# A change to a kernel

A Trainium2 kernel in raw Bass. Each change is traced through the code before it is run; then its result is given, and at the end why.

## The inputs

From the reference program:

~~~python
D_MODEL = 1024
BATCH = 1
SEQ = 256
DEPTH = 1
N_META = 16
CHUNK = 128
PAD = CHUNK - N_META
CONF_WIDTH = D_MODEL
CONF_KERNEL = 31
SSM_INNER = 2 * D_MODEL
SSM_HEAD_DIM = 64
SSM_HEADS = SSM_INNER // SSM_HEAD_DIM
SSM_GROUPS = 4
SSM_STATE = 128
SSM_CONV = 7
XBC_WIDTH = SSM_INNER + 2 * SSM_GROUPS * SSM_STATE
N_BRANCHES = 2
N_EXPERTS = 16
CAPACITY_FACTOR = 2
EXPERT_FF = 2 * D_MODEL
OFF_CONF = 0
OFF_Z = OFF_CONF + 2 * CONF_WIDTH
OFF_XBC = OFF_Z + SSM_INNER
OFF_DT = OFF_XBC + XBC_WIDTH
OFF_GATE = OFF_DT + 2 * SSM_HEADS
IN_WIDTH = OFF_GATE + N_BRANCHES * D_MODEL
EPS = 1e-6
GLA_HEADS = 4
GLA_DK = 64
GLA_DV = 128
GLA_GATE_RANK = 16
GLA_GATE_TEMP = 16.0
GLA_CHUNK = 64
SWA_HEADS = 8
SWA_KV_HEADS = 2
SWA_HEAD_DIM = 64
SWA_WINDOW = 128
SWA_BLOCK = 128
PEER_HEADS = 8
PEER_N_KEYS = 128
PEER_N_EXPERTS = PEER_N_KEYS * PEER_N_KEYS
PEER_QUERY_DIM = 256
PEER_TOPK = 16
PEER_TOKEN_BLOCK = 128
RMS_EPS = 1e-6
GLA_QK_WIDTH = GLA_HEADS * GLA_DK
def setup_inputs(seed=0):
    out = dict(first_inputs(seed))
    for name, value in second_inputs(seed + 1).items():
        if name != "x":
            out[name + "_2"] = value
    return out
def setup_inputs(seed=0):
    import zlib
    import numpy as np
    out = dict(_drawn_inputs(seed))
    spreads = {}
    factors = {'b_conf_dw': 3.736,
     'conf_ln_g': 6.147,
     'conf_ln_b': 6.094,
     'b_ssm_conv': 3.054,
     'ssm_d': 6.537,
     'w_ssm_norm': 4.605,
     'w_norm_ffn': 3.852,
     'norm1_g_2': 7.273,
     'norm2_g_2': 64.0,
     'b_gla_alpha_2': 8.0,
     'gla_norm_g_2': 24.645,
     'swa_sinks_2': 40.28,
     'swa_norm_g_2': 64.0,
     'final_g_2': 8.111}
    for name, (base, spread) in spreads.items():
        noise = np.random.default_rng([zlib.crc32(name.encode()), seed]).standard_normal(out[name].shape)
        drawn = base * np.exp(spread * noise) if base else spread * noise
        out[name] = __import__('jax').numpy.asarray(drawn.astype(out[name].dtype))
    for name, factor in factors.items():
        out[name] = (out[name] * factor).astype(out[name].dtype)
    return out
~~~

## The kernel

This version passes the check below. Parts that the changes do not touch are left out, as marked.

~~~python
from contextlib import ExitStack
import concourse.bass as bass
from concourse import mybir
P = 128
F32 = mybir.dt.float32
F32R = mybir.dt.float32r
U32 = mybir.dt.uint32
ACT = mybir.ActivationFunctionType
ALU = mybir.AluOpType
AX_X = mybir.AxisListType.X
D = 1024
KT = D // P
SEQ = 256
META = 16
T = META + SEQ
TT = ((0, 128), (128, 128), (256, T - 256))
EPS = 1e-6
CONF_TAPS = 31
CONF_PAD = CONF_TAPS // 2
# ... lines 20 to 24 left out
GROUPS = 4
# ... lines 26 to 32 left out
EXPERTS = 16
CAP = 2 * T // EXPERTS
FF = 2 * D
FT = FF // P
FIRST = 1
RING = 4
SLOT = 4096
# ... lines 40 to 50 left out
        self.sem, self.n = sem, 0
# ... lines 52 to 55 left out
    def link(self, eng, ins):
        self.step(ins)
        eng.wait_ge(self.sem, self.n)
# ... lines 59 to 64 left out
        self.freed = {}
# ... lines 66 to 75 left out
    def load(self, sp, i):
        if i >= RING:
            sp.wait_ge(*self.freed[i - RING])
        self.fetch(sp, i)
# ... lines 80 to 94 left out
    neg, exp, w_out, log_out = (s.sem(f"{name}_{k}") for k in ("neg", "exp", "w", "log"))
# ... lines 96 to 120 left out
SCANS = (FWD, BWD)
SCAN_COLS = [sum(n for _, n, _ in scan) for scan in SCANS]
DECAYS = 3
SCAN_ALL = sum(SCAN_COLS)
# ... lines 125 to 127 left out
ADA_AT = 288
# ... lines 129 to 164 left out
def mixer(nc, s):
    w, ps = s.t1, s.ps
    tiles, ada = plan_mixer(s)
    pos = {(kind, m): t for t, (kind, m, _, _) in enumerate(tiles)}
# ... lines 169 to 191 left out
        w.freed[unit] = (ada_done, k + 1)
# ... lines 193 to 213 left out
    with nc.Block() as block:
        @block.gpsimd
        def _(pool):
# ... lines 217 to 225 left out
            pool.affine_select(out=s.since[:, :, :], in_=s.since[:, :, :], compare_op=ALU.is_ge, fill=0.0,
                               base=0, pattern=[[P, len(TT)], [-1, T]], channel_multiplier=1).then_inc(masks, 1)
# ... lines 228 to 235 left out
        def _(sp):
# ... lines 237 to 240 left out
            before = {tiles[pos["ssm", m]][2]: m + 1 for m in range(1, 3)}
            for i in range(len(w.units)):
                w.load(sp, i)
                if i == ada[-1] + RING:
                    sp.wait_ge(ada_out, 1 + HALVES - 8)
                    for q in range(4):
                        sp.dma_start(s.mod48[q // 2:48:2, 64 * (q % 2):64 * (q % 2) + 64], s.modrow[32 * q:32 * q + 1, :, :])\
# ... lines 248 to 268 stand in the diff
            def convolve(padded, out, ms, taps, bias, n_taps, done):
                for j in range(n_taps):
                    for m in ms:
                        tap = taps[:, m * n_taps + j:m * n_taps + j + 1]
                        src = padded[:, m, j:j + T]
                        if j == 0:
                            ins = dve.tensor_scalar(out[:, m, :], src, tap, bias[:, m:m + 1], ALU.mult, ALU.add)
                        else:
                            dve.wait_ge(s.dve.sem, s.dve.n - (len(ms) - 1))
# ... lines 278 to 283 left out
                    if j == n_taps - 2:
                        dve.wait_ge(s.dve.sem, s.dve.n)
# ... lines 286 to 290 left out
            def conv_conf():
                for half in range(2):
# ... lines 293 to 296 left out
                    part = s.cpad[:, 4 * half:4 * half + 4, CONF_PAD:CONF_PAD + T]
# ... lines 298 to 459 left out
            for m in range(KT):
# ... lines 461 to 467 left out
                dve.tensor_tensor(s.u[:, m, :], s.u[:, m, :], s.gates[:, KT + m, :], ALU.add).then_inc(evac_d, 1)
# ... lines 469 to 482 left out
            link(dve.tensor_tensor(s.mod[:, :], ps[:, 3, 0:48], s.col("ada_b"), ALU.add))
            for m in range(KT):
                t = pos["out", m]
                dve.wait_ge(tiled, t + 1)
                dve.tensor_tensor(s.h[:, m, :], s.h[:, m, :], ps[:, t % 2, 0:T], ALU.add).then_inc(evac_d, 1)
                if m + 2 < KT:
                    lower_weights(parts_of[pos["out", m + 2]][0])
# ... lines 490 to 496 stand in the diff
                if t >= 2:
                    pe.wait_ge(*evac[t - 2])
                bank = ps[:, t % 2, :]
                if kind == "dt":
                    for j, (t0, n) in enumerate(TT):
                        for k in range(KT):
                            last = pe.matmul(bank[0:n, j * 64:j * 64 + 64], s.u[:, k, t0:t0 + n], wt[:, k, :],
                                             start=k == 0, stop=k == KT - 1)
                elif kind in ("sum", "var"):
                    pe.wait_ge(*((conf_done, KT) if kind == "sum" else (centred2, 1)))
                    src = s.conf if kind == "sum" else lngrid
                    for k in range(KT):
                        last = pe.matmul(bank[:, 0:T], s.ones[:, :], src[:, k, :], start=k == 0, stop=k == KT - 1)
                elif t not in parts_of:
                    for k in range(KT):
                        last = pe.matmul(bank[:, 0:T], wt[:, k, c:c + P], s.u[:, k, :], start=k == 0, stop=k == KT - 1)
                else:
                    hi, hi_sem, lo, lo_sem = {"conf": (s.conf_hi, c_hi, s.conf_lo, c_lo), "ssm": (s.y_hi, y_hi, s.y_lo, y_lo),
                                              "out": (s.m_hi, m_hi, s.u_lo, m_lo)}.get(kind, (s.u_hi_mid, u_hi, s.u_lo_mid, u_lo))
                    if t == mid[0]:
                        pe.wait_ge(u_lo, 1)
                    for n in parts_of[t]:
                        k0 = parts[n][1]
                        pe.wait_ge(w_hi, n + 1)
                        for src, sem in ((hi, hi_sem), (lo, lo_sem)):
                            for k in range(KT):
                                if m == 0 and t not in mid:
                                    pe.wait_ge(sem, k0 + k + 1)
# ... lines 525 to 530 stand in the diff
                                             start=False, stop=n == parts_of[t][-1] and k == KT - 1)
                last.then_inc(tiled, 1)
            def ada_products(k):
                wt = w.wait(pe, ada[k])
                at = 64 * k if k < 8 else ADA_AT
# ... lines 536 to 538 left out
                if k >= 8:
                    pe.wait_ge(y_out, k - 7)
# ... lines 541 to 554 left out
            def turn_sums():
                pe.wait_ge(sums, 1)
                for j, (t0, n) in enumerate(TT):
                    last = pe.matmul(ps[0:n, 3, 64 * j:64 * j + 64], s.csT[:, t0:t0 + n], s.ident[0:64, 0:64],
                                     is_transpose=True, start=True, stop=True)
# ... lines 560 to 567 left out
            def turn_x(i):
                j, q = i // 4, i % 4
                t0, n = TT[j]
# ... lines 571 to 574 left out
                for r in range(4):
                    last = pe.matmul(ps[0:n, 5 + i % 3, P * r:P * r + P], s.xbc[:, 4 * q + r, t0:t0 + n], s.ident[:, :],
                                     is_transpose=True, start=True, stop=True)
                last.then_inc(xt, 1)
            def rows(h):
# ... lines 580 to 585 left out
            def scan_pair(p):
# ... lines 587 to 589 left out
                for d in range(2):
                    for j, (t0, n) in enumerate(TT):
                        c0, width, at = SCANS[d][j]
# ... lines 593 to 598 left out
            def sum_squares(ms):
                for m in ms:
                    pe.wait_ge(squared, m + 1)
                    pe.matmul(ps[:, 7, 0:T], s.ones[:, :], s.sq[:, m % 4, :], start=m == 0, stop=m == IT - 1,
                              skip_group_check=True).then_inc(y_sum, 1)
# ... lines 604 to 655 left out
            for m in range(KT):
                proj(pos["ssm", m])
                if m == 3:
                    pe.wait_ge(ada_sent, 16 * 4)
# ... lines 660 to 680 stand in the diff
            def round_weights(n):
                act.wait_ge(*w.ready[parts[n][0]])
# ... lines 683 to 685 left out
                act.activation(upper_part(n), weights_of(n), ACT.Copy).then_inc(w_hi, 1)
# ... lines 687 to 718 left out
            def decays(h):
# ... lines 720 to 722 left out
                for d in range(2):
                    for j, (t0, n) in enumerate(TT):
                        c0, width, at = SCANS[d][j]
# ... lines 726 to 822 left out
            act.activation(s.std[:, :], ps[:, 7, 0:T], ACT.Sqrt, bias=s.eps[:, 0:1], scale=1.0 / INNER).then_inc(ystd, 1)
# ... lines 824 to 827 left out
            for m in range(KT):
                for n in parts_of[pos["ssm", m]]:
                    round_weights(n + 2)
                act.wait_ge(evac_d, KT + m + 1)
                act.activation(s.m_hi[:, m, :], s.u[:, m, :], ACT.Copy).then_inc(m_hi, 1)
            for m in range(KT):
                if m + 2 < KT:
                    round_weights(parts_of[pos["out", m + 2]][0])
                act.wait_ge(evac_d, 2 * KT + m + 1)
                act.activation(s.conf[:, m, :], s.h[:, m, :], ACT.Square).then_inc(hsq, 1)
SLOTS = EXPERTS * CAP
HALF = 64
PAIR = HALF + CAP
# ... lines 841 to 855 stand in the diff
    def source(e, u):
        if u < 8:
            rows = (s.d["w_gate"], s.d["w_up"])[u % 2][e, 256 * (u // 2):256 * (u // 2) + 256, :]
# ... lines 859 to 891 stand in the diff
            sp.wait_ge(products, 8 * e + u + 1 + FIRST)
        else:
            sp.wait_ge(down, 4 * e + u - 8 + 1 + FIRST)
# ... lines 895 to 936 stand in the diff
                                last = pe.matmul(s.ps[HALF * j:HALF * j + CAP, 2 * c + u % 2, :],
                                                 s.tokens[:, 2 * (u // 2) + k, :],
# ... lines 939 to 944 stand in the diff
                        last = pe.matmul(s.ps[:, 4, PAIR * q:PAIR * q + PAIR],
                                         s.hidden[:, c, :].rearrange("t (p q) -> t q p", q=4)[:, q, :],
                                         s.ident[0:PAIR, 0:PAIR], is_transpose=True, start=True, stop=True)
                    last.then_inc(turned, 1)
                    pe.wait_ge(turned_out, 2 * e + c + 1)
                    for j in range(2):
                        wd = arrived(pe, e, 8 + 2 * c + j)
                        for q in range(4):
                            for half in range(2):
                                last = pe.matmul(s.ps[HALF * half:HALF * half + CAP, 5, :],
                                                 s.hidden_t[:, c, q, HALF * j:HALF * j + CAP],
                                                 wd[q // 2][:, 1024 * (q % 2) + 512 * half:1024 * (q % 2) + 512 * half + 512],
# ... lines 957 to 1058 stand in the diff
            link(dve.tensor_tensor(exp[:, :, :], ps[:, 7, EXPERTS:4 * EXPERTS].rearrange("p (j e) -> p j e", j=3),
                                   s.row3[:, 0:3].unsqueeze(2).to_broadcast([P, 3, EXPERTS]), ALU.mult))
# ... lines 1061 to 1116 stand in the diff
GLA_BLOCKS = SEQ // GLA_BLOCK
KEPT = [GLA_BLOCK * b * (b + 1) // 2 for b in range(GLA_BLOCKS + 1)]
LIMIT = 80.0
QT = SEQ // P
SWA_HEADS = 8
SWA_ORDER = (0, 4, 1, 5, 2, 6, 3, 7)
def second_mixer(nc, s):
    w, ps, u0, x, m1 = s.w, s.ps, s.in2_first, s.x, s.m1
# ... lines 1125 to 1133 left out
    (squared, gains, summed, var, root, rstd, spread, scaled, normed, x_done, tiled, evac, alpha,
# ... lines 1135 to 1137 left out
     sspread, scat, out, added, x_sq, sum2, root2, rstd2, spread2, scaled2, normed2) = (s.sem(f"mix2_{k}") for k in names)
# ... lines 1139 to 1144 left out
    pos = {(kind, i): t for t, (kind, i, _) in enumerate(tiles)}
    FIRST_TILES = 5
    w.freed[U_QK] = (tiled, FIRST_TILES)
    w.freed[U_MIX] = (tiled, pos["v_swa", 0] + 1)
    w.freed[U_QS] = (tiled, pos["q_swa", 3] + 1)
    w.freed[U_V] = (tiled, pos["v", 1] + 1)
    w.freed[U_R] = (tiled, pos["r", 3] + 1)
# ... lines 1152 to 1184 left out
            def proj(t):
                kind, i, bank = tiles[t]
                before = [q for q in range(t) if tiles[q][2] == bank]
                if before:
                    pe.wait_ge(evac, before[-1] + 1)
                unit = w.wait(pe, {"k_swa": U_MIX, "q_swa": U_QS, "v": U_V, "v_swa": U_MIX, "r": U_R}[kind])
                if kind == "v":
                    for k in range(KT):
                        last = pe.matmul(ps[:, bank, :], m1[:, k, P * i:P * i + P], unit[:, k, :], start=k == 0, stop=k == KT - 1)
                elif kind == "v_swa":
                    for j in range(QT):
                        for k in range(KT):
                            last = pe.matmul(ps[:, bank, P * j:P * j + P], m1[:, k, P * j:P * j + P], unit[:, k, P + 16:2 * P + 16],
                                             start=k == 0, stop=k == KT - 1)
                else:
                    for k in range(KT):
                        last = pe.matmul(ps[:, bank, 0:SEQ], unit[:, k, P * i:P * i + P], m1[:, k, :], start=k == 0, stop=k == KT - 1)
                last.then_inc(tiled, 1)
# ... lines 1203 to 1615 left out
BATCHES = 2
TOKENS = 4
ROWS = 4
HELD = 4
LISTS_AHEAD = 48.0
LISTS_A_KEY = 1.5
SPREAD_A_KEY = 1.5
# ... lines 1623 to 1625 left out
        self.shifted, self.listed, self.hot = [], [], []
def list_work(dve, s, pace, sems):
    scores_out, shifted, exped, lists = sems
    link = lambda ins: s.dve.link(dve, ins)
# ... lines 1630 to 1723 left out
            def rest(i):
                dve.wait_ge(hi_done, i + 1)
                dve.tensor_tensor(s.row_lo[:, i % 2, :], s.rows[i % ROWS], s.row_hi[:, i % 2, :].bitcast(F32),
                                  ALU.subtract).then_inc(lo_done, 1)
# ... lines 1728 to 1803 left out
            def load(i):
                src = s.d["peer_u"][i] if i < KEYS else s.d["peer_v"][:, i - KEYS, :]
                sp.dma_start(s.rows[i % ROWS], src).then_inc(row_in[i % ROWS], 16)
# ... lines 1807 to 2006 left out
        sb = opener(stage)
# ... lines 2008 to 2021 left out
        sb = opener(stage)
# ... lines 2023 to 2039 left out
        s.held, rows = sb("held", [P, HELD, SEQ]), sb("rows", [P, 2, D])
        flat = s.u[:, :, :].rearrange("p k t -> p (k t)")
        s.rows = [rows[:, 0, :], rows[:, 1, :], flat[:, 0:D], flat[:, D:2 * D]]
# ... lines 2043 to 2050 left out
def build_program(nc, d, out):
    s = Core()
    s.nc, s.d, s.out = nc, d, out
    with ExitStack() as whole:
# ... lines 2055 to 2057 left out
        s.sem = lambda name: whole.enter_context(nc.semaphore(name))
        s.ps = whole.enter_context(nc.psum_tensor("ps", [P, 8, 512], F32))
        keep = opener(whole)
        s.dve = Chain(s.sem("dve_step"))
        s.small = keep("small", [P, SMALL_COLS])
        s.col = lambda name: s.small[:, SMALL[name][0]:SMALL[name][0] + SMALL[name][1]]
        s.ident, s.ones = keep("ident", [P, P]), keep("ones", [P, P])
        s.iota, s.row, s.eps = keep("iota", [P, T]), keep("row", [P, len(TT)]), keep("eps", [P, 1])
        s.std, s.gain, s.mod = keep("std", [P, T]), keep("gain", [P, KT]), keep("mod", [P, 48])
# ... lines 2067 to 2070 left out
        s.lists_t = keep("lists_t", [P, 3, SEQ])
# ... lines 2072 to 2075 left out
        s.w = Weights(ring, [s.sem(f"slot{i}_in") for i in range(RING)])
        s.w_router = opener(first_part)("w_router", [P, KT, EXPERTS])
        flat = s.lists_t[:, :, :].rearrange("p a b -> p (a b)")
        s.diag = [flat[:, P * k:P * k + P] if k < 6 else s.std[:, P * (k - 6):P * (k - 6) + P] for k in range(KT)]
# ... lines 2080 to 2082 left out
        s.sem = stage_sem
        s.expert_in, s.router_in = [s.sem(f"expert_in{q}") for q in range(EXPERT_RING)], s.sem("router_in")
        s.first_in = [s.sem(f"first_in{q}") for q in range(AHEAD)]
        plan_weights(s)
        s.load_expert_unit = expert_loader(s)
        with ExitStack() as early:
# ... lines 2089 to 2102 stand in the diff
                sb2 = opener(inner)
                sb2("cb_parts", [P, GROUPS, SCAN_ALL])
                flat = sb2("xpad_parts", [P, XT * (T + 2 * SSM_PAD)], F32R)
                at = 2 * SLOT - GROUPS * SCAN_ALL
                s.conf_hi = flat[:, at:at + KT * T].rearrange("p (k t) -> p k t", k=KT)
# ... lines 2108 to 2114 left out
            s.t1 = Weights(half.rearrange("p (q n) -> p q n", q=RING), [s.sem(f"column{i}_in") for i in range(RING)], first=3)
# ... lines 2116 to 2134 left out
            s.modrow = sb("modrow", [P, HALVES, 64])
            flat = s.xbc[:, IT:XT, :].rearrange("p k t -> p (k t)")
            s.xd = flat[:, 0:2 * 2 * 3 * P].rearrange("p (b d j c) -> p b d j c", b=2, d=2, j=3)
            s.mod48 = flat[0:48, 12 * P:13 * P]
            mixer(nc, s)
# ... lines 2140 to 2160 stand in the diff
        second_block(nc, s, opener, first_part)
def plan_weights(s):
    w, d = s.w, s.d
# ... lines 2164 to 2223 left out
~~~

## The check

Each version is built for the chip and then run in the instruction-level simulator with its race detector on. The run must end, and the outputs must be finite and agree with the reference within bounds. A version can fail by a data race, a semaphore race, a deadlock, NaN or inf, wrong values, a read of memory that it has not written, or a refusal by the build. The simulator fills memory that was never written with NaN and refuses most reads of bytes that still belong to an earlier tile.

## Change 1, to the kernel above

~~~diff
--- before.py
+++ after.py
@@ -248,21 +248,21 @@
                           .then_inc(ada_sent, 16)
                 if i in before:
                     sp.wait_ge(pair_done, PAIRS)
-                    s.load_expert_unit(sp, 0, AHEAD + before[i])
+                    s.load_expert_unit(sp, 0, before[i])
                 if i == tiles[pos["conf", 0]][2]:
                     sp.dma_start(s.w_router[:, :, :], s.d["w_router"].rearrange("(k p) e -> p k e", p=P)).then_inc(s.router_in, 16)
             sp.wait_ge(tiled, pos["ssm", KT - 1] + 1)
-            for u in range(AHEAD - 1):
+            s.load_expert_unit(sp, 0, 0)
+            for r in range(2):
                 for part in range(2):
-                    s.load_expert_unit(sp, 0, u, part)
-            s.load_expert_unit(sp, 0, AHEAD - 1, 0)
-            s.load_expert_unit(sp, 0, AHEAD)
+                    s.load_expert_unit(sp, 0, FIRST_ROOM + r, part)
+            s.load_expert_unit(sp, 0, FIRST_ROOM + 2, 0)
             sp.wait_ge(tiled, pos["out", 3] + 1)
-            s.load_expert_unit(sp, 0, AHEAD + 4)
+            s.load_expert_unit(sp, 0, 4)
             sp.wait_ge(tiled, pos["out", 7] + 1)
-            s.load_expert_unit(sp, 0, AHEAD - 1, 1)
-            s.load_expert_unit(sp, 0, AHEAD + 1)
-            s.load_expert_unit(sp, 0, AHEAD + 5)
+            s.load_expert_unit(sp, 0, 1)
+            s.load_expert_unit(sp, 0, 5)
+            s.load_expert_unit(sp, 0, FIRST_ROOM + 2, 1)
         @block.vector
         def _(dve):
             link = lambda ins: s.dve.link(dve, ins)
@@ -490,7 +490,7 @@
             dve.wait_ge(evac_d, 3 * KT)
         @block.tensor
         def _(pe):
-            def proj(t):
+            def proj(t, before_lower=None):
                 kind, m, unit, c = tiles[t]
                 if unit is not None:
                     wt = w.wait(pe, unit)
@@ -525,6 +525,8 @@
                                 last = pe.matmul(bank[:, 0:T], upper_part(n)[:, k, :], src[:, k0 + k, :],
                                                  start=src is hi and k0 + k == 0, stop=False)
                         last.then_inc(hi_used, 1)
+                        if before_lower is not None:
+                            before_lower()
                         pe.wait_ge(w_lo, n + 1)
                         for k in range(KT):
                             last = pe.matmul(bank[:, 0:T], weights_of(n, s.t1_lower)[:, k, :], hi[:, k0 + k, :],
@@ -660,21 +662,22 @@
                     pe.matmul(ps[:, 3, 0:48], s.mod48[0:48, :], s.ident[0:48, 0:48], is_transpose=True,
                               start=True, stop=True).then_inc(ada_t, 1)
             def norm_sums(m):
-                pe.wait_ge(hsq, m + 1)
+                pe.wait_ge(evac_d, 2 * KT + m + 1)
                 if m == 0:
                     pe.wait_ge(ystd, 1)
                     pe.wait_ge(router, 1)
                 for j, (t0, n) in enumerate(TT):
-                    pe.matmul(ps[0:n, 7, j:j + 1], s.conf[:, m, t0:t0 + n], s.ones[:, 0:1], start=m == 0 and j == 0,
-                              stop=False, skip_group_check=True)
+                    pe.matmul(ps[0:n, 7, EXPERTS * (j + 1):EXPERTS * (j + 2)], s.h[:, m, t0:t0 + n], s.w_router[:, m, :],
+                              start=m == 0 and j == 0, stop=False, skip_group_check=True)
+                pe.wait_ge(hsq, m + 1)
                 for j, (t0, n) in enumerate(TT):
-                    pe.matmul(ps[0:n, 7, EXPERTS * (j + 1):EXPERTS * (j + 2)], s.h[:, m, t0:t0 + n], s.w_router[:, m, :],
-                              start=False, stop=m == KT - 1, skip_group_check=True)
-            for m in range(KT):
+                    pe.matmul(ps[0:n, 7, j:j + 1], s.conf[:, m, t0:t0 + n], s.ones[:, 0:1], start=False,
+                              stop=m == KT - 1, skip_group_check=True)
+            for m in range(KT - 1):
                 proj(pos["out", m])
-                if m >= 2:
-                    norm_sums(m - 2)
-            norm_sums(KT - 2)
+                if m >= 1:
+                    norm_sums(m - 1)
+            proj(pos["out", KT - 1], before_lower=lambda: norm_sums(KT - 2))
             norm_sums(KT - 1)
         @block.scalar
         def _(act):
@@ -841,15 +844,18 @@
 ROUNDS = -(-CAP // 8)
 EXPERT_RING = 6
 AHEAD = 3
-SMALL_ROOMS = 1056
+FIRST_ROOM = 6
+BELOW_ROOMS = 9376
 UNITS = 12
+def in_room(e, u):
+    return isinstance(e, int) and e == 0 and FIRST_ROOM <= u < FIRST_ROOM + AHEAD
 def expert_place(e, u):
-    q = (u + EXPERT_RING - AHEAD) % EXPERT_RING
-    return q, UNITS // EXPERT_RING * e + (u - AHEAD) // EXPERT_RING + 1
+    i = UNITS * e + u - (AHEAD if UNITS * e + u >= FIRST_ROOM + AHEAD else 0)
+    return i % EXPERT_RING, i // EXPERT_RING + 1
 def expert_rows(s, e, u):
-    if isinstance(e, int) and UNITS * e + u < AHEAD:
-        return s.first_rows[u]
-    q = expert_place(0, u)[0]
+    if in_room(e, u):
+        return s.first_rows[u - FIRST_ROOM]
+    q = expert_place(e if isinstance(e, int) else 1, u)[0]
     slot = s.extra[:, q - 2, :] if q in (2, 3) else s.w.slots[:, (q + 2) % EXPERT_RING, :]
     return [slot[:, 2048 * k:2048 * k + 2048] for k in range(2)]
 def expert_loader(s):
@@ -859,33 +865,38 @@
             return rows.rearrange("(p k) f -> p k f", k=2)
         return s.d["w_down"][e, 512 * (u - 8):512 * (u - 8) + 512, :].rearrange("(p k n) m -> p k (n m)", k=2, n=2)
     def load(sp, e, u, part=None):
-        if UNITS * e + u < AHEAD:
-            sp.dma_start(s.first_rows[u][part], source(e, u)[:, part, :]).then_inc(s.first_in[u], 16)
+        if in_room(e, u):
+            r = u - FIRST_ROOM
+            sp.dma_start(s.first_rows[r][part], source(e, u)[:, part, :]).then_inc(s.first_in[r], 16)
         else:
             q = expert_place(e, u)[0]
             slot = s.extra[:, q - 2, :] if q in (2, 3) else s.w.slots[:, (q + 2) % EXPERT_RING, :]
             sp.dma_start(slot.rearrange("p (k f) -> p k f", k=2), source(e, u)).then_inc(s.expert_in[q], 16)
     return load
 def experts(nc, s):
-    names = ("rstd3", "std3", "shifted", "exp", "aff", "turned", "lists", "lists_t", "index_rows", "onehot", "tok", "tok_zero",
-             "tok_out", "tok_rest", "gathered", "gathered_out", "cleared")
-    (rstd3, std3, shifted, exped, aff_ready, turned_aff, lists, lists_t, index_rows, onehot_ready, tok, tok_zero,
-     tok_out, tok_rest, gathered, gathered_out, cleared) = (s.sem(f"route_{k}") for k in names)
-    names = ("picked", "products", "silu", "hidden", "turned", "turned_out", "down", "y", "onehot", "scattered", "added")
-    (picked, products, silu, hidden, turned, turned_out, down, y_out, onehot, scattered, added) = (
-        s.sem(f"expert_{k}") for k in names)
+    names = ("rstd3", "std3", "shifted", "exp", "aff", "turned", "aff_t", "placed", "place_t", "marked", "tok", "tok_zero",
+             "tok_out", "slot_at")
+    (rstd3, std3, shifted, exped, aff_ready, turned_aff, aff_t_out, placed, place_t, marked, tok, tok_zero,
+     tok_out, slot_at) = (s.sem(f"route_{k}") for k in names)
+    names = ("hot", "gathered", "tokens", "pick_row", "rows", "products", "silu", "hidden", "turned", "turned_out", "down", "y",
+             "matched", "spread", "scattered", "added", "cleared")
+    (hot, gathered, tokens_in, pick_row, rows_out, products, silu, hidden, turned, turned_out, down, y_out,
+     matched, spread, scattered, added, cleared) = (s.sem(f"expert_{k}") for k in names)
     w, load, ps, aff, exp = s.w, s.load_expert_unit, s.ps, s.aff, s.aff_exp
-    HALF_SLOTS = SLOTS // 2
+    place_cols = ps[:, 7, 0:3 * EXPERTS].rearrange("p (j e) -> p j e", j=3)
     def by_block(bank, r):
         return bank.rearrange("t (b k s p) -> t b k s p", b=2, k=2, s=2)[:, r // 2, :, r % 2, :]
-    def tok_part(part, j, q):
-        return part[0:TT[j][1], j, 512 * q:512 * q + 512]
+    def gathered_at(half):
+        return s.ps[:, 6 + half, T:T + 4 * CAP]
     def arrived(pe, e, u):
-        if isinstance(e, int) and UNITS * e + u < AHEAD:
-            pe.wait_ge(s.first_in[u], 32)
+        if in_room(e, u):
+            pe.wait_ge(s.first_in[u - FIRST_ROOM], 32)
+        elif isinstance(e, int):
+            q, count = expert_place(e, u)
+            pe.wait_ge(s.expert_in[q], 16 * count)
         else:
-            q, count = expert_place(0, u)
-            pe.wait_ge(s.expert_in[q], 16 * (UNITS // EXPERT_RING) * e + 16 * count)
+            q, count = expert_place(1, u)
+            pe.wait_ge(s.expert_in[q], 16 * (UNITS // EXPERT_RING) * e + 16 * (count - UNITS // EXPERT_RING))
         return expert_rows(s, e, u)
     def freed(sp, e, u):
         if u < 8:
@@ -895,42 +906,46 @@
     with nc.Block() as block:
         @block.sync
         def _(sp):
-            for i in range(AHEAD, UNITS * EXPERTS - EXPERT_RING):
-                freed(sp, i // UNITS, i % UNITS)
-                load(sp, (i + EXPERT_RING) // UNITS, (i + EXPERT_RING) % UNITS)
+            ringed = [(e, u) for e in range(EXPERTS) for u in range(UNITS) if not in_room(e, u)]
+            for i in range(len(ringed) - EXPERT_RING):
+                freed(sp, *ringed[i])
+                load(sp, *ringed[i + EXPERT_RING])
             for i in range(4):
                 freed(sp, EXPERTS - 1, 7 + i)
                 w.fetch(sp, s.in2_first + i)
         @block.gpsimd
         def _(pool):
-            def pick(half, e):
-                pool.wait_ge(products, 8 * e + 8 * EXPERTS // 2 * half + FIRST)
-                pool.tensor_copy(s.tokens[:, :, :], s.picked[half][:, :, bass.ds(e * CAP, CAP)]).then_inc(picked, 1)
-            for part in (s.tok_hi, s.tok_lo):
-                pool.memset(part[:, 2, :].bitcast(F32), 0.0).then_inc(tok_zero, 1)
-            pool.wait_ge(gathered_out, KT)
-            with pool.Fori(0, EXPERTS // 2) as e:
-                pick(0, e)
-            pool.wait_ge(gathered_out, 2 * KT)
-            with pool.Fori(0, EXPERTS // 2) as e:
-                pick(1, e)
+            def mark_row(e):
+                pool.wait_ge(rows_out, e)
+                pool.tensor_copy(s.pick_row[:, :], s.ident[0:EXPERTS, bass.ds(e, 1)].to_broadcast([EXPERTS, PAIR]))\
+                    .then_inc(pick_row, 1)
+            def mark_tokens(e):
+                pool.wait_ge(gathered, 2 * e)
+                pool.tensor_copy(s.hot[:, :, :], s.onehot[:, :, bass.ds(e * CAP, CAP)]).then_inc(hot, 1)
+            pool.memset(s.tok[:, 2, :], 0.0).then_inc(tok_zero, 1)
+            pool.tensor_copy(s.pick_row[:, :], s.ident[0:EXPERTS, 0:1].to_broadcast([EXPERTS, PAIR])).then_inc(pick_row, 1)
+            pool.wait_ge(marked, 2)
+            mark_tokens(1)
+            with pool.Fori(1, EXPERTS - 1) as e:
+                mark_row(e)
+                mark_tokens(e + 1)
+            mark_row(EXPERTS - 1)
         @block.tensor
         def _(pe):
-            def gather(half):
-                for m in range(KT):
-                    i = KT * half + m
-                    if i >= 2:
-                        pe.wait_ge(gathered_out, i - 1)
-                    for j in range(3):
-                        for part in (s.tok_hi, s.tok_lo):
-                            last = pe.matmul(ps[:, 6 + i % 2, 0:HALF_SLOTS], part[:, j, P * m:P * m + P],
-                                             s.onehot[:, j, HALF_SLOTS * half:HALF_SLOTS * (half + 1)],
-                                             start=j == 0 and part is s.tok_hi, stop=j == 2 and part is s.tok_lo)
+            def gather(e):
+                pe.wait_ge(hot, e + 1)
+                for half in range(2):
+                    for m in range(4):
+                        for j in range(3):
+                            last = pe.matmul(gathered_at(half)[:, CAP * m:CAP * m + CAP],
+                                             s.tok[:, j, P * (4 * half + m):P * (4 * half + m) + P], s.hot[:, j, :],
+                                             start=j == 0, stop=j == 2)
                     last.then_inc(gathered, 1)
-            def expert(e):
-                pe.wait_ge(picked, e + 1)
+            def expert(e, gather_next=True):
                 for u in range(8):
                     rows = arrived(pe, e, u)
+                    if u % 4 == 0:
+                        pe.wait_ge(tokens_in, 2 * e + u // 4 + 1)
                     for k in range(2):
                         for c in range(2):
                             for j in range(2):
@@ -939,6 +954,14 @@
                                                  rows[k][:, 1024 * c + 512 * j:1024 * c + 512 * j + 512],
                                                  start=u < 2 and k == 0, stop=u >= 6 and k == 1)
                     last.then_inc(products, 1)
+                pe.wait_ge(added, KT * e + FIRST)
+                if gather_next:
+                    gather(e + 1)
+                pe.wait_ge(pick_row, e + 1)
+                pe.wait_ge(tokens_in, 2 * e + (4 if gather_next else 2))
+                for bank, values in ((6, s.place_at), (7, s.aff_t)):
+                    last = pe.matmul(s.ps[0:PAIR, bank, 0:T], s.pick_row[:, :], values[:, :], start=True, stop=True)
+                last.then_inc(rows_out, 1)
                 for c in range(2):
                     pe.wait_ge(hidden, 2 * e + c + 1 + FIRST)
                     for q in range(4):
@@ -957,102 +980,104 @@
                                                  start=c + j + q == 0, stop=c == 1 and j == 1 and q == 3)
                         last.then_inc(down, 1)
                 pe.wait_ge(y_out, e + 1)
-                pe.wait_ge(onehot, e + 1)
+                pe.wait_ge(spread, e + 1)
                 for m in range(KT):
                     r = HALF * (m // 4)
                     pe.wait_ge(added, KT * e + max(m - 1, 0) + FIRST)
                     pe.matmul(s.ps[:, 6 + m % 2, 0:T], s.y[r:r + CAP, P * (m % 4):P * (m % 4) + P],
                               s.spread[r:r + CAP, :], start=True, stop=True).then_inc(scattered, 1)
+            def turn_tokens(i):
+                j, q = i // 2, i % 2
+                t0, n = TT[j]
+                for r in range(4):
+                    k = 4 * q + r
+                    last = pe.matmul(by_block(ps[0:n, i, :], r), s.h[:, k, t0:t0 + n],
+                                     s.diag[k].rearrange("q (p k) -> q k p", k=2), start=True, stop=True)
+                last.then_inc(tok, 1)
             for sem in (products, turned, down, scattered):
                 pe.sem_inc(sem, FIRST)
-            for j, (t0, n) in enumerate(TT):
-                for q in range(2):
-                    for r in range(4):
-                        k = 4 * q + r
-                        last = pe.matmul(by_block(ps[0:n, 2 * j + q, :], r), s.h[:, k, t0:t0 + n],
-                                         s.diag[k].rearrange("q (p k) -> q k p", k=2), start=True, stop=True)
-                    last.then_inc(tok, 1)
+            for i in range(3):
+                turn_tokens(i)
             pe.wait_ge(aff_ready, 1)
             for j, (t0, n) in enumerate(TT):
                 last = pe.matmul(ps[0:EXPERTS, 6, t0:t0 + n], aff[0:n, j, :], s.ident[0:n, 0:n],
                                  is_transpose=True, start=True, stop=True)
             last.then_inc(turned_aff, 1)
-            pe.wait_ge(lists, 1)
-            pe.wait_ge(tok_out, 2)
-            pe.wait_ge(tok_rest, 2)
-            for half in range(2):
-                pe.matmul(ps[:, half, 0:HALF_SLOTS], s.ones[0:EXPERTS, :], s.apart[:, HALF_SLOTS * half:HALF_SLOTS * (half + 1)],
-                          start=True, stop=True).then_inc(index_rows, 1)
-            pe.wait_ge(lists, 2)
-            pe.wait_ge(tok_out, 3)
-            pe.wait_ge(tok_rest, 3)
-            for q, rows in enumerate((s.index2, s.aff2)):
-                last = pe.matmul(ps[0:PAIR, 2, EXPERTS * q:EXPERTS * q + EXPERTS], rows[:, :],
-                                 s.ident[0:EXPERTS, 0:EXPERTS], is_transpose=True, start=True, stop=True)
-            last.then_inc(lists_t, 1)
-            pe.wait_ge(tok_zero, 2)
-            pe.wait_ge(tok_rest, 6)
-            pe.wait_ge(onehot_ready, 1)
+            for i in range(3, 6):
+                turn_tokens(i)
+            pe.wait_ge(placed, 1)
+            for j, (t0, n) in enumerate(TT):
+                last = pe.matmul(place_cols[0:n, j, :], s.place_at[:, t0:t0 + n], s.ident[0:EXPERTS, 0:EXPERTS],
+                                 is_transpose=True, start=True, stop=True)
+            last.then_inc(place_t, 1)
+            pe.wait_ge(tok_zero, 1)
+            pe.wait_ge(tok_out, 6)
             gather(0)
             pe.wait_ge(cleared, 1)
+            pe.wait_ge(marked, 2)
+            pe.wait_ge(aff_t_out, 1)
             expert(0)
-            pe.wait_ge(added, KT + FIRST)
-            pe.wait_ge(onehot_ready, 2)
-            gather(1)
-            pe.wait_ge(gathered_out, 2 * KT)
-            with pe.Fori(1, EXPERTS) as e:
+            with pe.Fori(1, EXPERTS - 1) as e:
                 expert(e)
+            expert(EXPERTS - 1, gather_next=False)
         @block.scalar
         def _(act):
-            def store_picked(half):
-                for m in range(KT):
-                    i = KT * half + m
-                    act.wait_ge(gathered, i + 1)
-                    act.activation(s.picked[half][:, m, :],
-                                   ps[:, 6 + i % 2, 0:HALF_SLOTS], ACT.Copy).then_inc(gathered_out, 1)
-            def expert(e):
+            def store_tokens(e):
+                for half in range(2):
+                    act.wait_ge(gathered, 2 * e + half + 1)
+                    act.activation(s.tokens[:, 4 * half:4 * half + 4, :], gathered_at(half).rearrange("p (m c) -> p m c", m=4),
+                                   ACT.Copy).then_inc(tokens_in, 1)
+            def expert(e, gather_next=True):
                 for c in range(2):
                     act.wait_ge(products, 8 * e + 7 + FIRST)
                     act.wait_ge(hidden, 2 * e + FIRST)
                     act.activation(s.silu[:, c, :], s.ps[0:PAIR, 2 * c, :], ACT.Silu).then_inc(silu, 1)
+                if gather_next:
+                    store_tokens(e + 1)
                 act.wait_ge(down, 4 * e + 4 + FIRST)
                 act.wait_ge(scattered, KT * e + FIRST)
                 act.activation(s.y[:, :], s.ps[0:PAIR, 5, :], ACT.Copy).then_inc(y_out, 1)
             act.activation(s.row3[:, 0:3], ps[:, 7, 0:3], ACT.Sqrt, bias=s.eps[:, 0:1], scale=1.0 / D).then_inc(std3, 1)
-            act.wait_ge(rstd3, 1)
+            act.activation(s.slot_at[:, 1:2], s.eps[:, 0:1], ACT.Exp)
+            act.wait_ge(shifted, 1)
+            act.activation(exp[:, :, :], exp[:, :, :], ACT.Exp).then_inc(exped, 1)
             for i in range(6):
                 j, q, n = i // 2, i % 2, TT[i // 2][1]
-                if i == 1:
-                    act.wait_ge(shifted, 1)
-                    act.activation(exp[:, :, :], exp[:, :, :], ACT.Exp).then_inc(exped, 1)
                 if j == 2:
-                    act.wait_ge(tok_zero, 2)
+                    act.wait_ge(tok_zero, 1)
                 act.wait_ge(tok, i + 1)
-                act.activation(tok_part(s.tok_hi, j, q), ps[0:n, i, :], ACT.Copy, scale=s.row3[0:n, j:j + 1])\
+                act.activation(s.tok[0:n, j, 512 * q:512 * q + 512], ps[0:n, i, :], ACT.Copy, scale=s.row3[0:n, j:j + 1])\
                    .then_inc(tok_out, 1)
-            store_picked(0)
+            store_tokens(0)
             expert(0)
-            store_picked(1)
-            with act.Fori(1, EXPERTS) as e:
+            with act.Fori(1, EXPERTS - 1) as e:
                 expert(e)
+            expert(EXPERTS - 1, gather_next=False)
         @block.vector
         def _(dve):
             link = lambda ins: s.dve.link(dve, ins)
-            def rest(i):
-                j, q, n = i // 2, i % 2, TT[i // 2][1]
-                dve.wait_ge(tok_out, i + 1)
-                dve.scalar_tensor_tensor(tok_part(s.tok_lo, j, q), ps[0:n, i, :], s.row3[0:n, j:j + 1],
-                                         tok_part(s.tok_hi, j, q).bitcast(F32), ALU.mult, ALU.subtract).then_inc(tok_rest, 1)
-            def mark(half):
-                dve.wait_ge(index_rows, half + 1)
-                for j in range(3):
-                    last = dve.tensor_scalar(s.onehot[:, j, HALF_SLOTS * half:HALF_SLOTS * (half + 1)],
-                                             ps[:, half, 0:HALF_SLOTS], s.row[:, j:j + 1], None, ALU.is_equal)
-                last.then_inc(onehot_ready, 1)
+            def expert(e):
+                for c in range(2):
+                    dve.wait_ge(silu, 2 * e + c + 1)
+                    dve.wait_ge(products, 8 * e + 8 + FIRST)
+                    dve.wait_ge(turned, 2 * e + FIRST)
+                    dve.tensor_tensor(s.hidden[:, c, :], s.silu[:, c, :], s.ps[0:PAIR, 2 * c + 1, :], ALU.mult)\
+                       .then_inc(hidden, 1)
+                dve.wait_ge(rows_out, e + 1)
+                dve.wait_ge(scattered, KT * e + FIRST)
+                dve.tensor_scalar(s.spread[:, :], s.ps[0:PAIR, 6, 0:T], s.slot_at[0:PAIR, 0:1], None, ALU.is_equal).then_inc(matched, 1)
+                dve.wait_ge(matched, e + 1)
+                dve.tensor_tensor(s.spread[:, :], s.spread[:, :], s.ps[0:PAIR, 7, 0:T], ALU.mult).then_inc(spread, 1)
+                for c in range(2):
+                    dve.wait_ge(turned, 2 * e + c + 1 + FIRST)
+                    dve.wait_ge(down, 4 * e + FIRST)
+                    dve.tensor_copy(s.hidden_t[:, c, :, :], s.ps[:, 4, 0:4 * PAIR].rearrange("p (q t) -> p q t", q=4))\
+                       .then_inc(turned_out, 1)
+                for m in range(KT):
+                    dve.wait_ge(scattered, KT * e + m + 1 + FIRST)
+                    dve.tensor_tensor(s.h[:, m, :], s.h[:, m, :], s.ps[:, 6 + m % 2, 0:T], ALU.add).then_inc(added, 1)
             for sem in (hidden, added):
                 dve.sem_inc(sem, FIRST)
-            dve.memset(s.index2[:, :], -1.0)
-            link(dve.memset(s.aff2[:, :], 0.0))
             dve.wait_ge(std3, 1)
             dve.reciprocal(s.row3[:, 0:3], s.row3[:, 0:3]).then_inc(rstd3, 1)
             dve.wait_ge(rstd3, 1)
@@ -1061,56 +1086,43 @@
             link(dve.tensor_reduce(s.row3[:, 3:6], exp[:, :, :], AX_X, ALU.max))
             dve.tensor_tensor(exp[:, :, :], exp[:, :, :], s.row3[:, 3:6].unsqueeze(2).to_broadcast([P, 3, EXPERTS]),
                               ALU.subtract).then_inc(shifted, 1)
-            rest(0)
+            dve.memset(ps[:, 7, 0:3 * EXPERTS], 0.0)
+            dve.tensor_scalar(s.row3[:, 6:7], s.row[:, 0:1], float(HALF), -float(HALF), ALU.is_ge, ALU.mult)
             dve.wait_ge(exped, 1)
             link(dve.tensor_reduce(s.row3[:, 3:6], exp[:, :, :], AX_X, ALU.add))
             link(dve.reciprocal(s.row3[:, 3:6], s.row3[:, 3:6]))
             dve.tensor_tensor(aff[:, :, :], exp[:, :, :], s.row3[:, 3:6].unsqueeze(2).to_broadcast([P, 3, EXPERTS]),
                               ALU.mult).then_inc(aff_ready, 1)
-            for i in range(1, 4):
-                rest(i)
+            dve.scalar_tensor_tensor(s.slot_at[:, 0:1], s.row[:, 0:1], 1.0, s.row3[:, 6:7], ALU.add, ALU.add).then_inc(slot_at, 1)
             dve.wait_ge(turned_aff, 1)
-            link(dve.tensor_copy(s.work[:, :], ps[0:EXPERTS, 6, 0:T]))
+            values = ps[0:EXPERTS, 6, 0:T]
             for r in range(ROUNDS):
                 at = slice(8 * r, 8 * r + 8)
-                link(dve.max(s.top[:, at], s.work[:, :]))
-                link(dve.max_index(s.top_at[:, at], s.top[:, at], s.work[:, :]))
-                if r + 1 < ROUNDS:
-                    link(dve.match_replace(s.work[:, :], s.top[:, at], s.work[:, :], -1.0))
-            link(dve.tensor_copy(s.index2[:, 0:CAP], s.top_at[:, 0:CAP]))
-            dve.tensor_tensor(s.apart.rearrange("e (f c) -> e f c", f=EXPERTS),
-                              s.index2[:, 0:CAP].unsqueeze(1).to_broadcast([EXPERTS, EXPERTS, CAP]),
-                              s.ident[0:EXPERTS, 0:EXPERTS].unsqueeze(2).to_broadcast([EXPERTS, EXPERTS, CAP]), ALU.mult)\
-               .then_inc(lists, 1)
-            for c in (0, HALF):
-                if c:
-                    dve.tensor_copy(s.index2[:, c:c + CAP], s.top_at[:, 0:CAP])
-                last = dve.tensor_copy(s.aff2[:, c:c + CAP], s.top[:, 0:CAP])
-            last.then_inc(lists, 1)
-            rest(4)
-            rest(5)
-            mark(0)
-            mark(1)
-            dve.wait_ge(lists_t, 1)
-            link(dve.tensor_copy(s.list_t[:, :], ps[0:PAIR, 2, 0:2 * EXPERTS]))
+                link(dve.max(s.top[:, at], values))
+                if r == ROUNDS - 1:
+                    link(dve.memset(s.top[:, CAP:8 * ROUNDS], -1.0))
+                link(dve.match_replace(s.work[:, :], s.top[:, at], values, -1.0))
+                values = s.work[:, :]
+            link(dve.tensor_scalar(s.picked[:, :], s.work[:, :], -1.0, None, ALU.is_equal))
+            link(dve.tensor_tensor_scan(s.rank[:, :], s.picked[:, :], s.picked[:, :], 0.0, ALU.add, ALU.max))
+            dve.tensor_tensor(s.place_at[:, :], s.rank[:, :], s.picked[:, :], ALU.mult).then_inc(placed, 1)
+            dve.tensor_copy(s.aff_t[:, :], ps[0:EXPERTS, 6, 0:T]).then_inc(aff_t_out, 1)
+            dve.wait_ge(place_t, 1)
+            dve.tensor_tensor(s.hot[:, :, :], place_cols[:, :, 0:1].to_broadcast([P, 3, CAP]),
+                              s.iota[:, 1:CAP + 1].unsqueeze(1).to_broadcast([P, 3, CAP]), ALU.is_equal)
+            dve.tensor_copy(s.place_t[:, :, :], place_cols).then_inc(hot, 1)
+            dve.wait_ge(hot, 1)
+            dve.wait_ge(tok_out, 6)
             dve.memset(ps[:, 0:6, :], 0.0).then_inc(cleared, 1)
-            with dve.Fori(0, EXPERTS) as e:
-                dve.wait_ge(scattered, KT * e + FIRST)
-                dve.tensor_scalar(s.spread[:, :], s.iota[0:PAIR, :], s.list_t[:, bass.ds(e, 1)],
-                                  s.list_t[:, bass.ds(e + EXPERTS, 1)], ALU.is_equal, ALU.mult).then_inc(onehot, 1)
-                for c in range(2):
-                    dve.wait_ge(silu, 2 * e + c + 1)
-                    dve.wait_ge(products, 8 * e + 8 + FIRST)
-                    dve.wait_ge(turned, 2 * e + FIRST)
-                    dve.tensor_tensor(s.hidden[:, c, :], s.silu[:, c, :], s.ps[0:PAIR, 2 * c + 1, :], ALU.mult)\
-                       .then_inc(hidden, 1)
-                    dve.wait_ge(turned, 2 * e + c + 1 + FIRST)
-                    dve.wait_ge(down, 4 * e + FIRST)
-                    dve.tensor_copy(s.hidden_t[:, c, :, :], s.ps[:, 4, 0:4 * PAIR].rearrange("p (q t) -> p q t", q=4))\
-                       .then_inc(turned_out, 1)
-                for m in range(KT):
-                    dve.wait_ge(scattered, KT * e + m + 1 + FIRST)
-                    dve.tensor_tensor(s.h[:, m, :], s.h[:, m, :], s.ps[:, 6 + m % 2, 0:T], ALU.add).then_inc(added, 1)
+            for j in range(3):
+                last = dve.tensor_tensor(s.onehot[:, j, CAP:SLOTS].rearrange("p (e c) -> p e c", c=CAP),
+                                         s.place_t[:, j, 1:EXPERTS].unsqueeze(2).to_broadcast([P, EXPERTS - 1, CAP]),
+                                         s.iota[:, 1:CAP + 1].unsqueeze(1).to_broadcast([P, EXPERTS - 1, CAP]), ALU.is_equal)
+            last.then_inc(marked, 2)
+            dve.wait_ge(slot_at, 1)
+            expert(0)
+            with dve.Fori(1, EXPERTS) as e:
+                expert(e)
             dve.wait_ge(added, KT * EXPERTS + FIRST)
 GLA_HEADS, GLA_DK, GLA_DV = 4, 64, 128
 GLA_BLOCK = 16
@@ -2089,14 +2101,11 @@
             s.extra = opener(early)("extra_early", [P, EXPERT_RING - RING, SLOT])
         with ExitStack() as ahead:
             sb = opener(ahead)
-            above = (EXPERT_RING - RING) * SLOT + 6 * D + KT * (SLOTS // 2) + SMALL_ROOMS
-            sb("room_above", [P, above])
-            s.first_room, picked = sb("first_room", [P, SLOT]), sb("picked_1", [P, KT, SLOTS // 2])
-            s.picked = [None, picked]
-            second = [picked[:, :, :].rearrange("p k t -> p (k t)"), s.u[:, :, :].rearrange("p k t -> p (k t)")]
+            sb("room_above", [P, (EXPERT_RING - RING) * SLOT + BELOW_ROOMS])
+            s.first_room, room = sb("first_room", [P, SLOT]), sb("half_room", [P, 2176])
             last_room = sb("last_room", [P, SLOT])
-            s.first_rows = [[room[:, 2048 * k:2048 * k + 2048] for k in range(2)] for room in (s.first_room, last_room)]
-            s.first_rows += [[rows[:, 0:2048] for rows in second]]
+            s.first_rows = [[room_[:, 2048 * k:2048 * k + 2048] for k in range(2)] for room_ in (s.first_room, last_room)]
+            s.first_rows += [[room[:, 0:2048], s.u[:, :, :].rearrange("p k t -> p (k t)")[:, 0:2048]]]
         with ExitStack() as stage:
             sb = opener(stage)
             with ExitStack() as inner:
@@ -2140,21 +2149,20 @@
         with ExitStack() as stage:
             sb = opener(stage)
             sb("extra_room", [P, EXPERT_RING - RING, SLOT])
-            s.tok_hi, s.tok_lo = sb("tok_hi", [P, 3, D], F32R), sb("tok_lo", [P, 3, D], F32R)
-            s.picked[0] = sb("picked_0", [P, KT, SLOTS // 2])
-            s.list_t = sb("list_t", [PAIR, 2 * EXPERTS])
-            s.aff, s.aff_exp, s.row3 = sb("aff", [P, 3, EXPERTS]), sb("aff_exp", [P, 3, EXPERTS]), sb("row3", [P, 6])
-            s.index2, s.aff2 = sb("index2", [EXPERTS, PAIR]), sb("aff2", [EXPERTS, PAIR])
-            s.work = s.std[0:EXPERTS, :]
-            s.top, s.top_at = sb("top", [EXPERTS, 8 * ROUNDS]), sb("top_at", [EXPERTS, 8 * ROUNDS], U32)
+            s.tok = sb("tok", [P, 3, D])
+            s.onehot, s.hot = sb("onehot", [P, 3, SLOTS]), sb("hot", [P, 3, CAP])
             s.tokens, s.spread = sb("tokens", [P, KT, CAP]), sb("spread", [PAIR, T])
-            sb("small_rest", [P, 88])
-            sb("first_rooms", [P, 2 * SLOT + KT * (SLOTS // 2)])
+            s.aff, s.aff_exp, s.row3 = sb("aff", [P, 3, EXPERTS]), sb("aff_exp", [P, 3, EXPERTS]), sb("row3", [P, 8])
+            s.top, s.picked, s.rank = sb("top", [EXPERTS, 8 * ROUNDS]), sb("picked", [EXPERTS, T]), sb("rank", [EXPERTS, T])
+            s.work, s.place_t = sb("replaced", [EXPERTS, T]), sb("place_t", [P, 3, EXPERTS])
+            s.place_at, s.aff_t = sb("place_at", [EXPERTS, T]), sb("aff_t", [EXPERTS, T])
+            s.pick_row, s.slot_at = sb("pick_row", [EXPERTS, PAIR]), sb("slot_at", [P, 2])
+            used = 3 * D + 3 * SLOTS + 104 + KT * CAP + T + 48 + 48 + 8 + 40 + 5 * T + 3 * EXPERTS + 104 + 8
+            sb("below_rooms", [P, BELOW_ROOMS - used])
+            sb("first_rooms", [P, 2 * SLOT + 2176])
             s.silu, s.hidden = (s.first_room[0:PAIR, 1024 * i:1024 * i + 1024].rearrange("p (c n) -> p c n", c=2) for i in range(2))
             s.hidden_t = s.first_room[:, 2048:2048 + 8 * PAIR].rearrange("p (c q t) -> p c q t", c=2, q=4)
             s.y = s.first_room[0:PAIR, 2048 + 8 * PAIR:2560 + 8 * PAIR]
-            s.onehot = sb("onehot", [P, 3, SLOTS], F32R)
-            s.apart = s.lists_t[:, :, :].rearrange("p a b -> p (a b)")[0:EXPERTS, 0:SLOTS]
             experts(nc, s)
         nc.clear_and_free_semaphores(list(stage_sems))
         nc.all_engine_barrier()
~~~

### Trace

1. Hunks in order.
 - Mixer `sp`: new unit numbers for the early weight loads.
 - `proj`: optional `before_lower` callback.
 - `norm_sums`: router products first, then row sums, bank 7, called one tile earlier.
 - Placement: `in_room`, `expert_place`, `expert_rows`, loader; rooms now hold units 6 to 8 of expert 0.
 - `experts`: new semaphores; `sp` loop over `ringed`; Pool `mark_row`/`mark_tokens`; PE gathers per expert into banks 6 and 7, columns 272 to 407; Act `store_tokens`; DVE builds ranks and `spread`.
 - Rooms and stage buffers re-laid.

2. Constants: T=272, CAP=34, SLOTS=544, PAIR=98, ROUNDS=5, KT=8, FIRST=1.

3. Do the early loads keep their old bytes? Old `expert_place(0,3)` gave q=(3+3)%6=0; new unit 0 gives i=0, q=0, count 1. Old 5 and 6 (q 2, 3) become units 2 and 3; old 7, 4, 8 (q 4, 1, 5) become 4, 1, 5. Same slots behind the same waits. The half in `s.u` still follows `tiled` at out 7.

4. Later placement. Unit (0,9): i=6, q 0, count 2. Expert e≥1: i=12e+u-3. For a register e, `expert_place(1,u)` gives 9+u, and the wait is 32e+16*(count-2). At e=1 this is 16*count; each further expert adds two turns of the ring. `ringed` has 189 entries, so entry i frees the slot of entry i+6. At the end (15,7) has i=184, q 4, `w.slots[0]`; then slots 1, 2, 3, as `(u+3)%6` gave before.

5. Do the rooms alias correctly? Old offset: 8192+6144+2176+1056=17568; new 8192+9376=17568. In the stage, `used` is 3072+1632+104+272+272+48+48+8+40+1360+48+104+8=7016, with 102, 98 and 2 words rounded to 104, 104 and 8. The old total reaches its constant with the same 8-word rounding (6→8, 98→104). So `first_rooms` starts at 17568.

6. `s.silu` overlays room 0, now unit 6. Is unit 6 still being read? Act waits `products, 8 * e + 7 + FIRST`: 8 at e=0, which is units 0 to 6 done. `hidden`, `hidden_t` and `y` come later and end at word 3344 of 4096. Units 7 and 8 lie elsewhere. No overlap in time.

7. Mixer tail. The first matmul in bank 7 now is the router product for m=0, j=0, 128 partitions, start=True; it clears the bits of the whole bank, as the Trainium skill's PSUM page says, so the rest with start=False overwrite and then add. Its `h` is covered by `evac_d, 2 * KT + m + 1`, the square by `hsq`. Could the callback in `proj` of out 7 block? It waits for out 6 evacuated, and `tiled` for out 6 was already issued. Act at m=6 has no rounding left and does the square. DVE's lower part for out 7 comes at m=5; its inner waits are left out. Out 7's open group is in bank 0 or 1, not 7.

8. Routing start. Act dropped `rstd3`, but waits `shifted`, which DVE increments after its own `rstd3` wait: the scale is ready. `s.work` no longer lies in `s.std`, which `diag` 6 and 7 still read in `turn_tokens(3..5)`; that removes a clash. `s.lists_t` is likewise unwritten here.

9. DVE memsets bank 7 columns 0:48 after the exp inputs were read with `link` and Act's Sqrt was met by `std3`. PE meanwhile uses banks 0 to 2. Transposes of `place_at` follow `placed`, after the memset. For j=2, partitions 16 to 127 hold the zeros, so `hot` there is 0 against 1..34, and `tok` rows are zeroed by Pool before Act's `tok_zero` wait.

10. Selection. Four rounds replace 32 values; in the fifth, columns 34:40 of `top` become -1, matching only entries already -1, replaced by -1. So 34 marks. The affinities are positive softmax results. The scan max(state+p, p) is an inclusive count; times `picked` gives 1..34 or 0. `max` and `match_replace` read one PSUM operand each; legal.

11. `slot_at`: row+1, minus 64 from partition 64 on: 1..34 and 1..34 for the two halves; partitions 34 to 63 get 35..64 and match nothing. `row3[:, 6:7]` is written without a link, but linked reduces follow it before the read on the FIFO queue. Act's Exp touches only column 1.

12. `hot` and `marked`. DVE's `hot` write and `place_t` copy precede hot=1. Pool's first further increment needs `marked, 2`, after DVE's own `hot` wait, so no other increment meets it. `mark_tokens(e)` waits gathered 2e, meaning gather(e-1) has ended, then hot becomes e+1: the value `gather(e)` wants. Column block 0 of `onehot` is never read.

13. `last.then_inc(marked, 2)`: is a compute increment of 2 allowed? The Trainium skill's overview says compute semaphores go up by 1, in a line on constraints. One increment of 2 meets both waits for 2 exactly; whether the builder rejects it is not shown. This stays open as a small risk.

14. PE in expert 0: products u=0..3 need tokens_in 1, u=4..7 need 2. Then `added` 1, gather(1) with hot 2, Act stores tokens after gathered 3 and 4 (the products finished earlier in PE order), tokens_in reaches 4, and only then do rows go to banks 6 and 7. Trip e=7: added 57, hot 9, gathered 17 and 18, tokens_in 18, pick_row 8. Expert 15: no gather, tokens_in 32 already there, pick_row 16.

15. Cycle check: Pool runs mark_tokens(1), mark_row(1) (rows_out 1), mark_tokens(2) (gathered 4, from expert 0), and so on. Each of these waits is on an earlier PE item. DVE does hidden, then rows_out e+1, whose PE chain needs only Act's silu and store. Act's store comes before its `down` wait. No cycle.

16. Banks: DVE reads 6 and 7 for `spread` after `rows_out`; PE scatters after `spread, e + 1`. Gather half 1 writes bank 7 while Act reads bank 6. Memset of banks 0 to 5 waits tok_out 6, and PE waits `cleared`. `aff_t` is read from bank 6 before `hot` lets gather(0) in. `spread` is rewritten only after scattered 8e+1.

17. `pick_row` rewrites wait rows_out e, so the PE has read it. Matmuls [16,98] by [16,272] are legal. Plain fp32 gathers replace the split pair, so values do not get coarser.

18. Weighing: no ordered pair was found broken. The riskiest new access is `s.silu` over unit 6's room, closed by `products, 8 * e + 7 + FIRST`; the increment of 2 remains the only open point. The forecast is that the version will pass.

Verdict before the run: it passes the check (chance of passing: 80 in 100).

### Result

The version passed the check. It also gave the right result on a Trainium2 chip.

## Why change 1 passed

A near version failed with a data race:

~~~text
PsumBankConflict: PSUM bank conflict (core 0): Activation READ(ps) and the earlier DVE READ(ps) both use PSUM bank 6, partitions 0-31, and nothing orders them: the earlier instruction is DVE instruction #742 and engine Activation is only synchronized with DVE instructions through #739.
Prior Instruction I-6814 : DVE MatchReplace wait:S[dve_step]>=405 out=[dt.float32@replaced_set:[[272, 16], [1, 272]]] in=[dt.float32@top_set:[[40, 16], [1, 8]], dt.float32@ps_set+3072:[[4096, 16], [1, 272]]] imm_value=-1.0  update:S[dve_step]++1
[cut]
~~~

From that version to this one (the hunks that bear on the fault; 2 others are left out):

~~~diff
--- before.py
+++ after.py
@@ -1045,7 +1046,4 @@
                 if j == 2:
                     act.wait_ge(tok_zero, 1)
-                if i == 5:
-                    act.wait_ge(turned_aff, 1)
-                    act.activation(s.aff_t[:, :], ps[0:EXPERTS, 6, 0:T], ACT.Copy).then_inc(aff_t_out, 1)
                 act.wait_ge(tok, i + 1)
                 act.activation(s.tok[0:n, j, 512 * q:512 * q + 512], ps[0:n, i, :], ACT.Copy, scale=s.row3[0:n, j:j + 1])\
@@ -1109,12 +1107,15 @@
             link(dve.tensor_tensor_scan(s.rank[:, :], s.picked[:, :], s.picked[:, :], 0.0, ALU.add, ALU.max))
             dve.tensor_tensor(s.place_at[:, :], s.rank[:, :], s.picked[:, :], ALU.mult).then_inc(placed, 1)
+            dve.tensor_copy(s.aff_t[:, :], ps[0:EXPERTS, 6, 0:T]).then_inc(aff_t_out, 1)
             dve.wait_ge(place_t, 1)
             dve.tensor_tensor(s.hot[:, :, :], place_cols[:, :, 0:1].to_broadcast([P, 3, CAP]),
-                              s.iota[:, 1:CAP + 1].unsqueeze(1).to_broadcast([P, 3, CAP]), ALU.is_equal).then_inc(hot, 1)
+                              s.iota[:, 1:CAP + 1].unsqueeze(1).to_broadcast([P, 3, CAP]), ALU.is_equal)
+            dve.tensor_copy(s.place_t[:, :, :], place_cols).then_inc(hot, 1)
+            dve.wait_ge(hot, 1)
             dve.wait_ge(tok_out, 6)
             dve.memset(ps[:, 0:6, :], 0.0).then_inc(cleared, 1)
             for j in range(3):
                 last = dve.tensor_tensor(s.onehot[:, j, CAP:SLOTS].rearrange("p (e c) -> p e c", c=CAP),
-                                         place_cols[:, j, 1:EXPERTS].unsqueeze(2).to_broadcast([P, EXPERTS - 1, CAP]),
+                                         s.place_t[:, j, 1:EXPERTS].unsqueeze(2).to_broadcast([P, EXPERTS - 1, CAP]),
                                          s.iota[:, 1:CAP + 1].unsqueeze(1).to_broadcast([P, EXPERTS - 1, CAP]), ALU.is_equal)
             last.then_inc(marked, 2)
~~~

The PSUM page of the Trainium skill decides the case: two engines on one bank and quadrant at once collide, read against read included. After `turned_aff`, bank 6 holds the turned affinities, and the first `dve.max` and `dve.match_replace` read it through `values = ps[0:EXPERTS, 6, 0:T]`.

In the near version Act also copied that bank into `s.aff_t`, behind only `act.wait_ge(turned_aff, 1)`. PE raises that semaphore after its wait on `aff_ready`, so Act was ordered after DVE's earlier work but not after the reads that follow. The message agrees: the DVE MatchReplace, #742, reads `ps_set+3072`, which is 6*512, and Activation is synchronized only through #739. The Act side is likely the removed activation; its instruction is cut.

Here DVE makes the copy itself, `dve.tensor_copy(s.aff_t[:, :], ps[0:EXPERTS, 6, 0:T])`, in one FIFO queue behind the other reads. Act next reads bank 6 in `store_tokens(0)`, after `gathered`. PE reaches `gather(0)` through `pe.wait_ge(hot, e + 1)`, and DVE increments `hot` after the copy. So each change of owner of bank 6 has a wait. The version also gave the right result on a chip.

The trace in hindsight. The forecast was right. Step 16 decided it with "`aff_t` is read from bank 6 before `hot` lets gather(0) in", which holds. The trace never asked whether Act and DVE could read bank 6 together, the place where the near version broke, so its reasons close that risk only in part.

One clause is false: step 15 says that the PE chain to `rows_out` needs only Act's silu and store, but PE also waits there on Pool, through `hot` in `gather(e + 1)` and through `pick_row`; those Pool items wait on earlier PE items and, before `mark_tokens(1)`, on DVE's `marked`, which PE has itself waited for before `expert(0)`, so no cycle follows. The 7016 and 17568 words, the 189 ring entries and the trip e=7 recount correctly.

Step 13's doubt is settled: `then_inc(marked, 2)` was built and passed. Step 7 left DVE's inner waits open, and step 11 rested on a left-out line for `s.row`.

To carry over. When a PSUM result gains a second reader, check that one engine does both reads or that a wait orders the two engines by bank and quadrant: a wait on the producer alone leaves two reads free to collide.
